# A change to a kernel

A Trainium2 kernel in Tile. Each change is traced through the code before it is run; then its result is given, and at the end why.

## The inputs

From the reference program:

~~~python
D_MODEL = 1024
BATCH = 1
SEQ = 512
DEPTH = 2
DEC_BATCH = 8
DEC_SEQ = 4
PAST_LEN = 2048
PAGE_SIZE = 128
HEAD_DIM = 64
D_MIX = D_MODEL
RET_HEADS = 6
MOBA_HEADS = 6
POOL_GROUPS = 4
RET_W = RET_HEADS * HEAD_DIM
MOBA_W = MOBA_HEADS * HEAD_DIM
POOL_W = D_MIX - RET_W - MOBA_W
POOL_GC = POOL_W // POOL_GROUPS
POOL_WINDOWS = (2, 4, 8, 16)
POOL_BUF = 15
RET_CHUNK = 128
MOBA_BLOCK = 256
MOBA_TOPK = 3
MOBA_QBLK = 32
ROPE_THETA = 10000.0
EPS = 1e-6
D_IN = 4 * RET_W + 4 * MOBA_W + 2 * POOL_W
kernel_name = "hybrid_retention_moba_pool_decode_step"
F32 = jnp.float32
_drawn_inputs = setup_inputs
def setup_inputs(seed: int = 0) -> dict:
    key = jax.random.key(seed)
    ks = jax.random.split(key, 16)
    n_pages = PAST_LEN // PAGE_SIZE
    n_pool = (DEC_BATCH * n_pages * 5) // 4
    page_table = jax.random.permutation(ks[0], n_pool)[:DEC_BATCH * n_pages].reshape(DEC_BATCH, n_pages).astype(jnp.int32)
    nrm = jax.random.normal
    return {
        "x_prompt": nrm(ks[1], (BATCH, SEQ, D_MODEL), F32),
        "x_sample": nrm(ks[2], (DEC_BATCH, DEC_SEQ, D_MODEL), F32),
        "cache_k": nrm(ks[3], (DEPTH, n_pool, PAGE_SIZE, MOBA_HEADS, HEAD_DIM), F32),
        "cache_v": nrm(ks[4], (DEPTH, n_pool, PAGE_SIZE, MOBA_HEADS, HEAD_DIM), F32),
        "state_ret": nrm(ks[5], (DEPTH, DEC_BATCH, RET_HEADS, HEAD_DIM, HEAD_DIM), F32),
        "state_pool": nrm(ks[6], (DEPTH, DEC_BATCH, POOL_BUF, POOL_W), F32),
        "page_table": page_table,
        "norm_w": 1.0 + 0.02 * nrm(ks[7], (DEPTH, D_MODEL), F32),
        "w_in": nrm(ks[8], (DEPTH, D_MODEL, D_IN), F32) * D_MODEL ** -0.5,
        "w_out": nrm(ks[9], (DEPTH, D_MIX, D_MODEL), F32) * D_MIX ** -0.5,
        "ret_gn_w": 1.0 + 0.02 * nrm(ks[10], (DEPTH, RET_W), F32),
        "q_norm_w": 1.0 + 0.02 * nrm(ks[11], (DEPTH, HEAD_DIM), F32),
        "k_norm_w": 1.0 + 0.02 * nrm(ks[12], (DEPTH, HEAD_DIM), F32),
        "pool_w": nrm(ks[13], (DEPTH, POOL_GROUPS, POOL_GC, POOL_GC), F32) * POOL_GC ** -0.5,
        "pool_b": 0.02 * nrm(ks[14], (DEPTH, POOL_GROUPS, POOL_GC), F32),
        "pool_scale": 1.0 + 0.1 * nrm(ks[15], (DEPTH, POOL_W), F32),
    }
def setup_inputs(seed=0):
    import zlib
    import numpy as np
    out = dict(_drawn_inputs(seed))
    spreads = {}
    factors = {'ret_gn_w': 5.795, 'q_norm_w': 8.0, 'k_norm_w': 8.465, 'pool_b': 7.42}
    for name, (base, spread) in spreads.items():
        noise = np.random.default_rng([zlib.crc32(name.encode()), seed]).standard_normal(out[name].shape)
        drawn = base * np.exp(spread * noise) if base else spread * noise
        out[name] = __import__('jax').numpy.asarray(drawn.astype(out[name].dtype))
    for name, factor in factors.items():
        out[name] = (out[name] * factor).astype(out[name].dtype)
    return out
~~~

## The kernel

This version passes the check below. Parts that the changes do not touch are left out, as marked.

~~~python
import math
from contextlib import ExitStack
import numpy as np
import concourse.bass as bass
import concourse.tile as tile
from concourse import mybir
from concourse._compat import with_exitstack
F32 = mybir.dt.float32
F32R = mybir.dt.float32r
I32 = mybir.dt.int32
AF = mybir.ActivationFunctionType
OP = mybir.AluOpType
AX = mybir.AxisListType.X
PSUM = bass.MemoryType.PSUM
D = 1024
SEQ = 512
NS = 32
NTOK = SEQ + NS
NB = 8
NQ = 4
H = 6
HD = 64
PAST = 2048
PAGES = 16
PAGE = 128
BLOCKS = 8
EPS = 1e-6
BIG = 1e30
PBUF = 15
UW = PBUF + SEQ + NB * (PBUF + NQ)
U0S = PBUF + SEQ
WINDOWS = (2, 4, 8, 16)
COLS = {"rq": (0, 384), "rk": (384, 384), "rv": (768, 384), "rg": (1152, 384),
        "mq": (1536, 384), "mk": (1920, 384), "mv": (2304, 384), "mg": (2688, 384),
        "pu": (3072, 256), "pg": (3328, 256)}
WIDE = ["mq", "mk", "mv", "mg", "rq", "rk", "rv", "rg", "o0", "o1"]
NARROW = ["pu", "pg", "o2"]
TOKENS = ["mq", "mv", "mk", "rq", "rv", "rk", "o0", "o1", "o2"]
OUTC = {"o0": (0, 384), "o1": (384, 384), "o2": (768, 256)}
CST = {}
def _constants():
    parts = []
    def add(name, a):
        a = np.asarray(a, np.float32).reshape(a.shape[0], -1)
        full = np.zeros((128, a.shape[1]), np.float32)
        full[:a.shape[0]] = a
        c0 = sum(p.shape[1] for p in parts)
        CST[name] = (c0, c0 + a.shape[1])
        parts.append(full)
    i128 = np.arange(128)
    add("ident", np.eye(128))
    add("causal", np.where(i128[None, :] <= i128[:, None], 0.0, -BIG))
    add("retmask", (i128[None, :] >= i128[:, None]) * 1.0)
    gam = 1.0 - 2.0 ** (-5.0 - np.arange(H, dtype=np.float64))
    ret_pos = np.zeros((128, 5))
    rope_pos = np.zeros((128, 5), np.float32)
    for t in range(4):
        ret_pos[:, t] = t * 128 + i128
# ... lines 59 to 69 left out
    add("cos", np.concatenate([cos, cos], -1))
    add("sin", np.concatenate([-sin, sin], -1))
    r = i128 % 32
    rj, rh, rq = i128 // 32, r // 4, r % 4
    add("hmask", (rh[:, None] == np.arange(H)[None, :]) * 1.0)
    tok = np.arange(NS)
    own = np.stack([((tok // 4)[None, :] == (4 * g + rj)[:, None]) & ((tok % 4)[None, :] <= rq[:, None])
                    for g in range(2)], 1)
    add("ownadd", np.where(own, 0.0, -BIG))
    add("ownmul", own * 1.0)
    add("bmask", (np.arange(96) % NS // 4)[:, None] == np.arange(NB)[None, :])
    add("lower", np.broadcast_to((np.arange(8)[None, :] < np.arange(8)[:, None])[None] * 1.0, (128, 8, 8)))
    win = np.stack([np.array(WINDOWS)[2 * f + i128 // 64] for f in range(2)], 1)
    add("rcnt", 1.0 / np.minimum(np.arange(16)[None, None, :] + 1, win[:, :, None]))
    add("rwin", 1.0 / win)
    return np.ascontiguousarray(np.concatenate(parts, 1))
_CONST = _constants()
RES = {"acc": 2, "tr": 2, "att": 2, "dec": 1, "pv": 1, "qk": 3, "t1": 2, "t2": 1, "dP": 1,
       "dPT": 1, "P": 2, "PT": 2, "whl": 5, "wraw": 4, "pk": 4, "pv_": 4, "qT": 1, "kT": 1, "kl": 1, "tv": 1, "pt": 1,
       "tabs": 1, "s2": 1, "ks": 1, "kTs": 1, "oPT": 1, "On": 1, "vst": 1, "kst": 1}
SHAPES = {"qk": 384, "t1": 384, "t2": 384, "dP": 256, "dPT": 256, "P": 512, "PT": 512,
          "wraw": 768, "pk": 768, "pv_": 768, "qT": 3072, "kT": 3072, "kl": 1536, "tv": 1536, "pt": 1536, "tabs": 768,
          "s2": UW, "ks": 384, "kTs": 96, "oPT": 128, "On": 512, "vst": 384, "kst": 384}
SP_PRIO = 2
WARM = 1
class _Plan:
    HOP = 0.12
    def __init__(self):
        self.free = {e: 0.0 for e in ("PE", "ACT", "DVE", "POOL", "SP")}
        self.dma_free = 0.0
        self.done = {}
        self.res = {k: [0.0] * n for k, n in RES.items()}
        self.tasks = []
        self.seq = 0
        self.now = 0.0
        self.engine = None
        self.stage = 0
        self.dur = 0.0
        self.late = []
    def spawn(self, gen, prio=5, at=None):
        self.seq += 1
        t = {"gen": gen, "prio": (prio, self.seq), "ready": self.now if at is None else at}
        t["want"] = next(gen)
        self.tasks.append(t)
    def use(self, engine, us):
        assert engine == self.engine, (engine, self.engine)
        self.dur += us
    def flag(self, *key, at=None):
        self.late.append(("flag", key, at))
    def put(self, name, n=1, at=None):
        self.late.append(("put", name, n, at))
    def dma(self, kb, issue=0.6):
        self.dur += issue
        self.dma_free = max(self.dma_free, self.now + issue) + kb / 350.0
        return self.dma_free + 1.9
    def _start(self, t):
        engines, keys, get = t["want"]
        at = t["ready"]
# ... lines 128 to 146 left out
    def run(self):
        while self.tasks:
            best = None
            for t in self.tasks:
                s = self._start(t)
                if s is not None and (best is None or (s[0], t["prio"]) < best[0]):
                    best = ((s[0], t["prio"]), s[1], t)
            assert best is not None, [(t["prio"], t["want"]) for t in self.tasks]
            (self.now, _), self.engine, t = best
            for name in t["want"][2]:
                r = self.res[name]
                r.remove(min(r))
            self.dur, self.late = 0.0, []
            self.stage += 1
            try:
                t["want"] = next(t["gen"])
            except StopIteration:
                self.tasks.remove(t)
            end = self.now + self.dur
            self.free[self.engine] = max(self.free[self.engine], end)
            t["ready"] = end + self.HOP
            for what, *x in self.late:
                if what == "flag":
                    self.done[x[0]] = end + self.HOP if x[1] is None else x[1]
                else:
                    self.res[x[0]] += [end + self.HOP if x[2] is None else x[2]] * x[1]
def R(engines, keys=(), get=()):
    return engines, tuple(keys), tuple(get)
class _Timed:
    def __init__(self, plan, name, eng):
        self.plan, self.name, self.eng, self.last = plan, name, eng, None
    @staticmethod
    def _span(x):
        lo = x.offset % x.ap[0][0]
        return x.tensor.name, lo, lo + sum(st * (n - 1) for st, n in x.ap[1:])
# ... lines 182 to 211 left out
def trunk(ctx, tc, depth, xp, xs, kv, sret, spool, pt, nrow, lpar, w384, w256, cst, y0,
          o_yp, o_ys, o_kp, o_vp, o_ks, o_vs, o_rp, o_rs, o_pp, o_ps):
    nc = tc.nc
    S = nc.sync
    X = _Plan()
    V, A, G = _Timed(X, "DVE", nc.vector), _Timed(X, "ACT", nc.scalar), _Timed(X, "POOL", nc.gpsimd)
    const = ctx.enter_context(tc.tile_pool(name="const", bufs=1))
    work = ctx.enter_context(tc.tile_pool(name="work", bufs=1))
    psum = ctx.enter_context(tc.tile_pool(name="psum", bufs=1, space=PSUM))
    E = mybir.EngineType
    ctx.enter_context(tc.manual_schedule(engines={E.PE, E.Activation, E.DVE, E.Pool}))
    def sb(shape, name, bufs, tag=None, dt=F32):
        return work.tile(shape, dt, name=name, tag=tag or name, bufs=bufs)
    def buf(tag):
        if tag == "whl":
            return sb([128, 2, 768], tag, RES[tag], dt=F32R)
        if tag == "kl":
            return sb([128, SHAPES[tag]], tag, RES[tag], dt=F32R)
        if tag in ("vst", "kst", "oPT"):
            return sb([96, SHAPES[tag]], tag, RES[tag], dt=F32R)
        return sb([128, SHAPES[tag]], tag, RES[tag])
    def ps(tag):
        if tag == "att":
            return psum.tile([128, 2, 512], F32, name=tag, tag=tag, bufs=1)
        return psum.tile([128, 512], F32, name=tag, tag=tag, bufs=RES[tag])
    def mm(out, lhsT, rhs, start=True, stop=True):
        nc.tensor.matmul(out, lhsT, rhs, start=start, stop=stop)
        columns = max(rhs.free_size(), lhsT.free_size()) * (4 if lhsT.dtype == F32 else 1)
        beside = out.offset >= out.ap[0][0]
        X.use("PE", 0.03 if beside else 0.002 + columns * 0.000417)
    def tr(out, in_, n):
        nc.tensor.transpose(out, in_, ident[:n, :n])
        X.use("PE", 0.107 if n > 32 else 0.06)
    def copy(out, in_):
        {"ACT": A.copy, "DVE": V.tensor_copy, "POOL": G.tensor_copy}[X.engine](out, in_)
    def add2(out, in0, in1, op):
        {"POOL": G, "DVE": V}[X.engine].tensor_tensor(out=out, in0=in0, in1=in1, op=op)
    def send(out, in_, kb, keys=(), give=None):
        def g():
            yield R("SP", keys)
            S.dma_start(out, in_)
            at = X.dma(kb)
            if give:
                X.put(give, at=at)
        X.spawn(g(), 3, X.now + X.dur + X.HOP)
    mix = const.tile([128, 8, SEQ], F32, name="mix")
    mixs = const.tile([128, 8, NS], F32, name="mixs")
    def ytile(t, c0=0, W=D):
        return mix[:, c0 // 128:(c0 + W) // 128, t * 128:(t + 1) * 128]
    def col3(x):
        return x.rearrange("p (k c) -> p k c", c=128)
    def heads(x):
        return x.rearrange("p (h e) -> p h e", h=H)
    ctile = const.tile([128, _CONST.shape[1]], F32, name="cst")
    ptt = const.tile([1, NB * PAGES], I32, name="ptt")
    def C(name):
        a, b = CST[name]
        return ctile[:, a:b]
# ... lines 270 to 276 left out
    XT = const.tile([128, 8, 2, NTOK], F32R, name="XT")
    X32 = const.tile([128, 8, NS], F32, name="X32")
    mhalf = const.tile([128, 8], F32, name="mhalf")
    qblk = const.tile([128, 3, NB, 32], F32, name="qblk")
    Sst = [const.tile([128, 3, 128], F32, name=f"Sst{i}") for i in range(2)]
    def rsq(out, x, n, rows, scale, eps=EPS):
        G.tensor_scalar(out, x, scale, eps, op0=OP.mult, op1=OP.add)
        G.tensor_tensor(out=out, in0=out, in1=mhalf[:rows, :n], op=OP.pow)
# ... lines 285 to 287 left out
    def width(n):
        return 384 if n in WIDE else 256
    def slices(n):
        return (3, 2, 1, 0) if n[0] == "o" else (0, 1, 2, 3)
    def raw_tag(ci, s_):
        return "pk" if ci == 0 and s_ > 1 else "wraw"
    def read_raw(ci, s_):
        readers[ci, s_] -= 1
        if not readers[ci, s_]:
            X.put(raw_tag(ci, s_))
    def load_weights():
        for ci, (l, n) in enumerate(chunks):
            W = width(n)
            src = w384[l, WIDE.index(n)] if n in WIDE else w256[l, NARROW.index(n)]
            for s_ in slices(n):
                tag = raw_tag(ci, s_)
                yield R("SP", (), [tag])
                raw = raws[ci, s_] = buf(tag)
                S.dma_start(raw[:, :2 * W], src[s_])
                readers[ci, s_] = 2 if n in TOKENS else 1
                X.flag("raw", ci, s_, at=X.dma(W))
                X.flag("issued", ci, s_)
    def split_weights():
        for ci, (l, n) in enumerate(chunks):
            W2 = 2 * width(n)
            for s_ in slices(n):
# ... lines 314 to 316 left out
                def low(hl=hl, W2=W2, ci=ci, s_=s_):
                    yield R("DVE|POOL")
                    add2(hl[:, 1, :W2], raws[ci, s_][:, :W2], hl[:, 0, :W2].bitcast(F32), OP.subtract)
                    read_raw(ci, s_)
                    X.flag("w", ci, s_)
                X.spawn(low(), 4, X.now + X.dur + X.HOP)
    PASSES = ((0, 0), (1, 0), (0, 1))
    KS_IN = list(range(8))
    KS_OUT = [6, 7, 4, 5, 2, 3, 0, 1]
    def tok_piece(ci, n, t, a, ks, i):
        W = width(n)
        k = ks[i]
        w0, w1 = (wt[ci, k // 2][:, lo, (k % 2) * W:(k % 2 + 1) * W] for lo in range(2))
        for j, (xl, wl) in enumerate(PASSES):
            mm(a[:, :W], XT[:, k, xl, t * 128:(t + 1) * 128], w1 if wl else w0,
               start=i == 0 and j == 0, stop=i == 7 and j == 2)
    def feat_piece(ci, n, f, half, a, ks, i):
        W = width(n)
        k = ks[i]
        n0, n1 = (0, 256) if half == 0 else (256, NTOK)
        c0 = (k % 2) * W + f * 128
        for j, (xl, wl) in enumerate(PASSES):
            mm(a[:, :n1 - n0], wt[ci, k // 2][:, wl, c0:c0 + 128], XT[:, k, xl, n0:n1],
               start=i == 0 and j == 0, stop=i == 7 and j == 2)
    def chunk(ci, outs, ks=KS_IN):
        for oi_, (piece, keys, post) in enumerate(outs):
            for i in range(0, 8, 2):
                s_ = ks[i] // 2
                yield R("PE", [("w", ci, s_)] + ([] if i else list(keys)), [] if i else ["acc"])
                if i == 0:
                    a = ps("acc")
                piece(a, ks, i)
                piece(a, ks, i + 1)
                if oi_ == len(outs) - 1:
                    X.put("whl")
            X.spawn(post(a), 1, X.now + X.dur + X.HOP)
    def sample_piece(ci, n, x, keys, post):
        half = width(n) // 2
        order_ = slices(n)
        yield R("PE", [("raw", ci, s_) for s_ in order_] + list(keys), ["dec"])
        a = ps("dec")
        for s_ in order_:
            for d in range(2):
                for m in range(2):
                    p0 = 64 * d + NS * m
                    mm(a[p0:p0 + NS, :half], x[:, 2 * s_ + d, :], raws[ci, s_][:, (2 * d + m) * half:][:, :half],
                       start=s_ == order_[0], stop=s_ == order_[3])
            read_raw(ci, s_)
        X.spawn(post(a), 1, X.now + X.dur + X.HOP)
    kvt = {}
    def load_pages(part):
        tag = ("pk", "pv_")[part]
        for l in range(depth):
            for g in range(2):
                for n in range(BLOCKS):
                    for j in range(4):
# ... lines 373 to 380 left out
                        for half in range(2):
                            S.dma_start(t_[:, half],
                                        kv[l][bass.ds(pages[2 * j + half], 1), :, part * 384:(part + 1) * 384]
                                        .rearrange("o p f -> (o p) f"))
                            X.flag("kv", l, g, n, j, part, half, at=X.dma(196, 0.56))
    def rmsnorm(l, t, L):
        rows = 128 if t < 4 else NS
        tag = ("qT", "kT", "tv", "tv", "PT")[t]
        st = sb([128, 3], "rst", 4)
        if t == 4:
            yield R("SP", [("ys", l)], ["P", "P"])
            x = [buf("P")[:rows] for _ in range(2)]
            for half in range(2):
                S.dma_start(x[half], (xs if l == 0 else y0[SEQ:, :])[:, half * 512:half * 512 + 512])
                X.flag("xs", l, at=X.dma(64))
            x = [col3(h) for h in x]
            yield R("ACT", [("xs", l)], [tag, tag])
            xn = [buf(tag)[:rows] for _ in range(2)]
            for half in range(2):
                A.activation(col3(xn[half]), x[half], AF.Square, accum_out=st[:rows, half:half + 1])
            yield R("POOL")
            G.tensor_tensor(out=st[:rows, 0:1], in0=st[:rows, 0:1], in1=st[:rows, 1:2], op=OP.add)
        else:
            x = ytile(t)
            first = l == 0 and t == 0
            yield R("ACT", [("y", 0, 0, 0) if first else ("y", l, t)], [tag])
            xn = buf(tag)[:, :D]
            xn3 = col3(xn)
            if first:
                A.activation(xn3[:, 0:4], x[:, 0:4], AF.Square, accum_out=st[:, 0:1])
# ... lines 411 to 414 left out
            else:
                A.activation(xn3, x, AF.Square, accum_out=st[:, 0:1])
                yield R("POOL")
            x, xn = [x[:, 0:4], x[:, 4:8]], [xn[:, 0:512], xn[:, 512:D]]
        rsq(st[:rows, 2:3], st[:rows, 0:1], 1, rows, 1.0 / D)
        c0 = t * 128
        left = [2]
        def turned(half):
            yield R("PE", [("cst0",)], ["tr"])
            p = ps("tr")
            for i in range(4):
                tr(p[:, i * rows:(i + 1) * rows], xn[half][:, i * 128:(i + 1) * 128], rows)
            left[0] -= 1
            if t == 4 or not left[0]:
                X.put(tag)
            pv = p[:, :4 * rows].rearrange("p (k n) -> p k n", k=4)
            ksl = slice(half * 4, half * 4 + 4)
            yield R("ACT")
            A.copy(XT[:, ksl, 0, c0:c0 + rows], pv)
            if t == 4:
                A.copy(X32[:, ksl, :], pv)
            yield R("DVE")
            V.tensor_tensor(out=XT[:, ksl, 1, c0:c0 + rows], in0=pv,
                            in1=XT[:, ksl, 0, c0:c0 + rows].bitcast(F32), op=OP.subtract)
            X.put("tr")
            X.flag("x", l, t, half)
        for half in range(2):
            if half == 0 or t == 0:
                yield R("DVE", [("row", l)])
                row = col3(L["row"][:rows])
            V.scalar_tensor_tensor(col3(xn[half]), x[half], st[:rows, 2:3], row[:, half * 4:half * 4 + 4],
                                   op0=OP.mult, op1=OP.mult)
            if t == 4:
                X.put("P")
            X.spawn(turned(half), 0, X.now + X.dur + X.HOP)
        if t == 4:
            X.flag("normed", l)
    def join_sample(a, out, W):
        half = W // 2
        yield R("ACT", (), ["t2"])
        t_ = buf("t2")
        A.copy(t_[:64, :half], a[64:128, :half])
        yield R("DVE")
        for m in range(2):
            rows = slice(NS * m, NS * m + NS)
            V.tensor_tensor(out=out[:, m * half:(m + 1) * half], in0=a[rows, :half], in1=t_[rows, :half], op=OP.add)
        X.put("t2")
        X.put("dec")
    def projected(a, dst, t, Ct, St, scale=None):
        rows = 128 if t < 4 else NS
        src = a[:, :384]
        if t == 4:
            yield from join_sample(a, dst[:NS], 384)
            src = dst[:NS]
        s3, d3 = heads(src), heads(dst[:rows])
# ... lines 470 to 480 left out
        V.tensor_tensor(out=t1, in0=s3, in1=Ct[:rows][:, None, :].to_broadcast([rows, H, HD]), op=OP.mult)
        sa = St[:rows, 0:32][:, None, :].to_broadcast([rows, H, 32])
        sb_ = St[:rows, 32:64][:, None, :].to_broadcast([rows, H, 32])
        V.tensor_tensor(out=t2[:, :, 0:32], in0=s3[:, :, 32:64], in1=sa, op=OP.mult)
        V.tensor_tensor(out=t2[:, :, 32:64], in0=s3[:, :, 0:32], in1=sb_, op=OP.mult)
# ... lines 486 to 501 left out
        V.tensor_tensor(out=d3, in0=t1, in1=scale[:, :, None].to_broadcast([rows, H, HD]), op=OP.mult)
        X.put("t1")
        X.put("t2")
    def stacked(src, dst, low):
        yield R("ACT")
        for i in range(3):
            if i != low:
                A.copy(dst[NS * i:NS * i + NS], src)
        yield R("DVE")
        V.tensor_tensor(out=dst[NS * low:NS * low + NS], in0=src, in1=dst[:NS].bitcast(F32), op=OP.subtract)
    def to_feat(src, dst, rows, keys=()):
        yield R("PE", keys, ["tr"])
        p = ps("tr")
        for i in range(3):
            tr(p[:, i * rows:(i + 1) * rows], src[:, i * 128:(i + 1) * 128], rows)
        yield R("ACT|DVE")
        copy(dst(), p[:, :3 * rows].rearrange("p (k n) -> p k n", k=3))
        X.put("tr")
    def feat_tile(L, name, tag, src, t):
        if t == 0:
            yield R("PE", (), [tag])
            L[name] = buf(tag)[:, :3 * SEQ].rearrange("p (i n) -> p i n", i=3)
            X.flag(name, id(L))
        yield from to_feat(src, lambda: L[name][:, :, t * 128:(t + 1) * 128], 128, [(name, id(L))])
# ... lines 526 to 535 left out
        p = ps("tr")
# ... lines 537 to 540 left out
        half = slice(0, 64), slice(64, 128)
# ... lines 542 to 555 left out
    def to_blocks(src, dst):
        yield R("PE", (), ["tr"])
        p = ps("tr")
        for i in range(3):
            tr(p[:, i * NS:(i + 1) * NS], src[:, i * 128:(i + 1) * 128], NS)
        yield R("ACT|DVE")
        for i in range(3):
            for h2 in range(2):
                hs = slice(64 * h2, 64 * h2 + 64)
                c0 = (2 * i + h2) * 4
                copy(dst[hs, i, :, c0:c0 + 4], p[hs, i * NS:(i + 1) * NS].rearrange("p (b q) -> p b q", b=NB))
        X.put("tr")
    def head_pick(pv_, out):
        yield R("DVE")
        V.tensor_tensor(out=heads(pv_), in0=heads(pv_), in1=hmb, op=OP.mult)
        V.tensor_reduce(out=out(), in_=pv_.rearrange("p (h e) -> p e h", h=H), axis=AX, op=OP.add)
        X.put("pv")
    def to_mix(o_, mul, keys=()):
        yield R("PE", keys, ["tr"])
        p = ps("tr")
        tr(p[:64, :128], o_, 128)
        yield R("DVE")
        for h2 in range(2):
            mul(p[:64, :128].rearrange("e (j h q) -> e h j q", j=4, h=8)[:, h2:6:2], slice(64 * h2, 64 * h2 + 64))
        X.put("tr")
# ... lines 581 to 583 left out
        st = sb([128, 3, H, 2], "gst", 3)
# ... lines 585 to 588 left out
        def scaled(by, op):
            o3 = on[:, :n * HD].rearrange("p (h e) -> p h e", h=n)
            V.tensor_tensor(out=o3, in0=o3, in1=by.to_broadcast([128, n, HD]), op=op)
        if n == 1:
            yield R("POOL")
            rsq(st[:, 1, :n, 0], st[:, 0, :n, 1], n, 128, 1.0)
            yield R("DVE")
            V.tensor_scalar(on, on, st[:, 0, 0, 0:1], st[:, 1, 0, 0:1], op0=OP.subtract, op1=OP.mult)
            return
        key = ("gn", X.stage)
        def deviation():
            yield R("POOL")
            rsq(st[:, 1, :n, 0], st[:, 0, :n, 1], n, 128, 1.0)
            X.flag(*key)
        X.spawn(deviation(), 1, X.now + X.dur + X.HOP)
        yield R("DVE")
        scaled(st[:, 0, :n, 0:1], OP.subtract)
        yield R("DVE", [key])
        scaled(st[:, 1, :n, 0:1], OP.mult)
    def layer(l):
        ci = l * len(order)
        L = {}
        def parameters():
            yield R("SP" if l else "ACT", (), ["pt"])
            rowp = L["rowp"] = buf("pt")
            if l:
                L["row"] = rowp[:, :D]
                S.dma_start(rowp[:, :D], nrow[l:l + 1, :D].to_broadcast([128, D]))
                X.flag("row", l, at=X.dma(512))
            else:
                nc.scalar.dma_start(rowp[0:1, :D], nrow[l:l + 1, :D])
                X.use("ACT", 0.06)
                X.flag("row1", at=X.now + 2.2)
                X.spawn(spread_row(), 0)
            X.flag("rowp issued", l)
            yield R("SP", [("cst1 issued",)])
            S.dma_start(rowp[:, D:D + 256], nrow[l:l + 1, D:].to_broadcast([128, 256]))
            X.flag("rowq", l, at=X.dma(128))
            yield from tables(0)
            yield from tables(1)
            yield R("DVE", [("normed", l)])
            X.put("pt")
        def spread_row():
            yield R("POOL")
            ones = L["rowp"][0:1, D + 256:D + 384]
            G.memset(ones, 1.0)
            yield R("PE", [("row1",)], ["att", "att"])
            a = ps("att")
            for i in range(2):
                mm(a[:, i], ones, L["rowp"][0:1, i * 512:(i + 1) * 512])
            L["row"] = a.rearrange("p i n -> p (i n)")
            X.flag("row", l)
            yield R("DVE", [("normed", l)])
            X.put("att", 2)
        def scales():
            yield R("SP", [("rowq", l)])
            par = L["par"] = sb([128, 7 + 256], "par", 1)
            S.dma_start(par, lpar[l])
            X.flag("par", l, at=X.dma(132))
            yield R("DVE", [("par", l)])
            gnw = L["gnw"] = sb([128, 3], "gnw", 1)
            V.tensor_scalar(gnw, par[:, 0:3], 0.5, None, op0=OP.mult)
            psc = L["psc"] = sb([128, 4], "psc", 1)
            V.tensor_scalar(psc[:, 0:2], par[:, 5:7], 0.5, None, op0=OP.mult)
            V.tensor_tensor(out=psc[:, 2:4], in0=psc[:, 0:2], in1=par[:, 3:5], op=OP.mult)
            X.flag("consts", l)
        def tables(i):
            yield R("DVE", [("rowq", l), ("cst1",)], ["tabs"])
            tabs = L["tabs", i] = buf("tabs")[:, :10 * HD].rearrange("p (j t e) -> p j t e", j=2, t=5)
            for j, base in enumerate((cos, sin)):
                c0 = D + 128 * i + 64 * j
                V.scalar_tensor_tensor(tabs[:, j], base, (0.125, 1.0)[i],
                                       L["rowp"][:, c0:c0 + 64][:, None, :].to_broadcast([128, 5, HD]),
                                       op0=OP.mult, op1=OP.mult)
            X.flag("tabs", l, i)
        def row_max(src, g, col):
            V.tensor_reduce(out=L["stat"][g][:, 0, col:col + 1], in_=src, axis=AX, op=OP.max, negate=True)
        def row_exp(P, src, g, col):
            st = L["stat"][g]
            A.activation(P, src, AF.Exp, bias=st[:, 0, col:col + 1], accum_out=st[:, 1, col:col + 1])
        def unit(g, n):
            keys = [[("kv", l, g, n, j, part, half) for j in range(4) for half in range(2)] for part in range(2)]
            yield R("PE", keys[0] + [("qblk", l)], ["dec"])
            a = ps("dec")
            for i in range(3):
                for j in range(4):
                    mm(a[32 * j:32 * j + 32, :256].rearrange("p (h n) -> p h n", h=2), qblk[:, i, 4 * g + j, :],
                       kvt[l, g, n, j, 0][:, :, i * 128:(i + 1) * 128], start=i == 0, stop=i == 2)
            X.put("pk", 4)
# ... lines 678 to 680 left out
            P, PT = buf("dP"), buf("dPT")
            row_exp(P, a[:, :256], g, n)
            A.activation(PT, a[:, :256], AF.Copy, accum_out=L["stat"][g][:, 2, n:n + 1])
            X.put("dec")
            yield R("PE", (), ["tr"])
            p = ps("tr")
# ... lines 687 to 691 left out
            X.put("tr")
            yield R("PE", keys[1] + ([("comb", l, 0)] if g else []), ["pv"])
            o_ = ps("pv")
            for i in range(2):
                for j in range(4):
                    mm(o_[32 * j:32 * j + 32, :384], PT[:, i * 128 + 32 * j:i * 128 + 32 * j + 32],
                       kvt[l, g, n, j, 1][:, i, :], start=i == 0, stop=i == 1)
            X.put("pv_", 4)
            X.put("dPT")
            def out():
                if ("On", g) not in L:
                    L["On", g] = sb([128, 8, HD], "On", 1)
                return L["On", g][:, n, :]
            yield from head_pick(o_[:, :384], out)
            X.flag("unit", l, g, n)
        def own_unit(g):
            yield R("PE", [("kTs", l), ("qblk", l)], ["dec"])
            a = ps("dec")
            for i in range(3):
                for j in range(4):
                    mm(a[32 * j:32 * j + 32, :NS], qblk[:, i, 4 * g + j, :], L["kTs"][:, i, :],
                       start=i == 0, stop=i == 2)
            if g:
# ... lines 715 to 717 left out
            V.tensor_tensor(out=s_, in0=a[:, :NS], in1=C("ownadd")[:, g * NS:(g + 1) * NS], op=OP.add)
            X.put("dec")
            row_max(s_, g, 8)
            yield R("ACT", (), ["dP"])
            P = buf("dP")[:, :NS]
            row_exp(P, s_, g, 8)
            yield R("PE", (), ["tr"])
            p = ps("tr")
# ... lines 726 to 728 left out
            PT = buf("oPT")
            yield from stacked(p[:NS, :128], PT, 2)
            X.put("tr")
            yield R("PE", [("vst", l)], ["pv"])
            o_ = ps("pv")
            mm(o_[:, :384], PT, L["vst"])
            X.put("oPT")
            yield from head_pick(o_[:, :384], lambda: L["own"][g])
            X.flag("own", l, g)
        def own_units():
            for g in range(2):
                yield from own_unit(g)
            X.put("vst")
        def combine(g):
# ... lines 743 to 770 left out
            V.tensor_tensor(out=On, in0=On, in1=c_[:, 2, 0:8, None].to_broadcast([128, 8, HD]), op=OP.mult)
            o_ = sb([128, HD], "row", 2)
            V.tensor_reduce(out=o_, in_=On.rearrange("p n e -> p e n"), axis=AX, op=OP.add)
            X.flag("comb", l, g)
            V.scalar_tensor_tensor(o_, L["own"][g], c_[:, 2, 8:9], o_, op0=OP.mult, op1=OP.add)
            def mul(p, hs):
                m_ = mixs[hs, 3:6, 16 * g:16 * g + 16].rearrange("p k (j q) -> p k j q", j=4)
                V.tensor_tensor(out=m_, in0=p, in1=m_, op=OP.mult)
            yield from to_mix(o_, mul, [("mg", l, f, 1) for f in range(3)])
            X.flag("dec", l, g)
        def post_mq(t):
            def f(a):
# ... lines 783 to 792 left out
                else:
                    L["own"] = [sb([128, HD], "own", 2) for _ in range(2)]
                    L["stat"] = [sb([128, 4, 9], "stat", 2) for _ in range(2)]
                    yield from to_blocks(q_[:NS], qblk)
                    X.put("qk")
                    X.flag("qblk", l)
                    for g in range(2):
                        for n in range(BLOCKS):
# ... lines 801 to 803 left out
        def stack(vs):
            yield R("ACT", (), ["vst"])
            L["vst"] = buf("vst")
            yield from stacked(vs[:NS, :384], L["vst"], 1)
            X.flag("vst", l)
# ... lines 809 to 856 left out
        def attention(qi, i):
# ... lines 858 to 860 left out
            a = ps("att")
# ... lines 862 to 872 left out
            def head(h2):
                yield R("ACT", (), ["P"])
                P = buf("P")[:, :n]
# ... lines 876 to 885 left out
                p = ps("tr")
# ... lines 887 to 897 left out
            o_ = ps("pv")
# ... lines 899 to 916 left out
        def useg(f):
            return L["U"][:, f, U0S:].rearrange("p (b n) -> p b n", b=NB)
        def start_pool():
            yield R("SP", (), ["t2", "pt"])
            hist = buf("t2")[:, :2 * NB * PBUF].rearrange("p (f n) -> p f n", f=2)
            U = L["U"] = buf("pt")[:, :2 * UW].rearrange("p (f n) -> p f n", f=2)
            S.dma_start(hist, spool[l].rearrange("f p n -> p f n"))
            X.flag("hist", l, at=X.dma(120))
            yield R("DVE", [("hist", l)])
            V.memset(U[:, :, 0:PBUF], 0.0)
            for f in range(2):
                V.tensor_copy(useg(f)[:, :, 0:PBUF], hist[:, f].rearrange("p (b n) -> p b n", b=NB))
            X.put("t2")
            X.flag("U", l)
        def post_pu(f, half):
            def g(a):
                n0 = 256 * half
                yield R("ACT|DVE", [("U", l)])
                copy(L["U"][:, f, PBUF + n0:PBUF + n0 + 256], a[:, :256])
                if half:
                    copy(useg(f)[:, :, PBUF:], a[:, 256:256 + NS].rearrange("p (b q) -> p b q", b=NB))
                X.put("acc")
                if half:
                    X.spawn(pool(f), 2, X.now + X.dur + X.HOP)
                    if f == 1:
                        X.spawn(pool_state(), 3, X.now + X.dur + X.HOP)
            return g
        def pool_state():
            yield R("ACT", (), ["t2"])
            hout = buf("t2")[:, :2 * NB * PBUF].rearrange("p (f b n) -> p f b n", f=2, b=NB)
            for f in range(2):
                A.copy(hout[:, f], useg(f)[:, :, NQ:])
            yield R("SP")
            S.dma_start(o_ps[l].rearrange("f p n -> p f n"), hout.rearrange("p f b n -> p f (b n)"))
            X.put("t2", at=X.dma(120))
            yield R("SP")
            S.dma_start(o_pp[l].rearrange("f p n -> p f n"), L["U"][:, :, SEQ:SEQ + PBUF])
            X.flag("poolout", l, at=X.dma(60))
# ... lines 955 to 987 left out
                a = ps("dec")
# ... lines 989 to 1080 left out
        def load_state():
            yield R("SP", (), ["pt"])
            L["S0"] = buf("pt").rearrange("p (i b e) -> p i b e", i=3, b=NB)
            S.dma_start(L["S0"], sret[l].rearrange("i p (b e) -> p i b e", b=NB))
            X.flag("S0", l, at=X.dma(786))
# ... lines 1086 to 1088 left out
            u_ = ps("pv")
# ... lines 1090 to 1120 left out
            a = ps("att")
# ... lines 1122 to 1133 left out
            o_ = ps("pv")
# ... lines 1135 to 1149 left out
            p = ps("tr")
# ... lines 1151 to 1162 left out
        def ret_sample():
            rqblk = L["rqblk"]
            for g in range(2):
                yield R("PE", [("rqs", l)], ["dec"])
                a = ps("dec")
# ... lines 1168 to 1176 left out
                p = ps("tr")
# ... lines 1178 to 1184 left out
                x_ = ps("dec")
                for i in range(3):
                    for j in range(4):
                        mm(x_[32 * j:32 * j + 32, :HD], rqblk[:, i, 4 * g + j, :], S0[:, i, 4 * g + j, :],
                           start=i == 0, stop=i == 2)
                if g:
                    X.put("tabs")
                    X.put("kTs")
                yield R("ACT")
                xc = sb([128, HD], "row", 2)
                A.copy(xc, x_[:, :HD])
                X.put("dec")
                yield R("PE", [("rvs", l)], ["pv"])
                o_ = ps("pv")
                mm(o_[:, :384], at, L["rvst"])
                X.put("oPT")
                on = sb([128, HD], "row", 2)
                yield from head_pick(o_[:, :384], lambda: on)
                V.tensor_tensor(out=on, in0=on, in1=xc, op=OP.add)
                yield from group_norm(on, 1)
                def mul(p, hs):
                    V.tensor_tensor(out=mixs[hs, 0:3, 16 * g:16 * g + 16].rearrange("p k (j q) -> p k j q", j=4),
                                    in0=p, in1=L["gnw"][hs, :, None, None].to_broadcast([64, 3, 4, 4]), op=OP.mult)
                yield from to_mix(on, mul)
            X.flag("rets", l)
            for h in range(H):
# ... lines 1211 to 1214 left out
                add2(ve.bitcast(F32R).rearrange("p (b e) -> p b e", b=NB),
                     L["rvst"][:, None, h * 64:(h + 1) * 64].bitcast(F32).to_broadcast([96, NB, HD]),
                     C("bmask")[:96, :, None].to_broadcast([96, NB, HD]), OP.mult)
                yield R("PE", [("kst", l)], ["pv"])
                o_ = ps("pv")
                mm(o_, L["kst"][:, i * 128:(i + 1) * 128], ve.bitcast(F32R))
                X.put("s2")
                yield R("DVE")
                s_ = S0[hs, i].rearrange("p b e -> p (b e)")
                V.tensor_tensor(out=s_, in0=s_, in1=o_[hs, :], op=OP.add)
                X.put("pv")
                yield R("ACT")
                A.mul(s_, s_, C("gsam")[hs, i:i + 1])
# ... lines 1228 to 1230 left out
            S.dma_start(o_rs[l].rearrange("i p f -> p i f"), S0.rearrange("p i b e -> p i (b e)"))
            X.put("pt", at=X.dma(786))
        def split_mix(t):
            c0 = t * 128
# ... lines 1235 to 1246 left out
        def residual():
            for name in ("o0", "o1", "o2"):
                c0, W = OUTC[name]
                for t in (0, 4, 1, 2, 3):
# ... lines 1251 to 1257 left out
                    S.dma_start(res[:rows, :W], src)
                    X.flag("res", l, name, t, at=X.dma(W * rows / 256))
        def post_out(name, t):
            c0, W = OUTC[name]
            rows = 128 if t < 4 else NS
            got = [("res", l, name, t)]
            def f(a):
                if t < 4:
                    yield R("DVE", got)
                    res = L["res", name, t]
                    out = ytile(t, c0, W)
                    V.tensor_tensor(out=out, in0=col3(a[:, :W]), in1=col3(res[:, :W]), op=OP.add)
                    X.put("acc")
                else:
# ... lines 1272 to 1278 left out
                if t == 4:
                    yield R("SP")
                    S.dma_start(o_ys[:, c0:c0 + W] if l == depth - 1 else y0[SEQ:, c0:c0 + W], z_)
                    at = X.dma(48)
                    X.put("t1", at=at)
                    if name == "o2":
                        X.flag("ys", l + 1, at=at)
                elif l == depth - 1:
                    send(col3(o_yp[t * 128:t * 128 + 128, c0:c0 + W]), out, W / 2)
                elif name == "o2":
                    X.flag("y", l + 1, t)
                    send(col3(y0[t * 128:t * 128 + rows, :]), ytile(t), 512)
            return f
        def dense():
            c = lambda n: ci + order.index(n)
            feat = lambda n, f, h: (lambda a, ks, i: feat_piece(c(n), n, f, h, a, ks, i))
            halves = [(f, h) for f in range(3) for h in range(2)]
            def tokens(n, post, keys=lambda t: [], ks=KS_IN):
                piece = lambda t: (lambda a, ks, i: tok_piece(c(n), n, t, a, ks, i))
                return chunk(c(n), [(piece(t), keys(t), post(t)) for t in range(4)], ks)
            seen4 = [("x", l, 4, 0), ("x", l, 4, 1)]
            mixed = [("dec", l, g) for g in range(2)] + [(n, l, f, 1) for n, m in (("pg", 2), ("rg", 3)) for f in range(m)]
            for n, post, x, keys in (("mq", post_mq, X32, seen4), ("mv", post_mv, X32, seen4),
                                     ("mk", post_mk, X32, seen4), ("rq", post_rq, X32, [("pool", l, 1)]),
                                     ("rv", post_rv, X32, []), ("rk", post_rk, X32, []),
                                     ("o0", lambda t: post_out("o0", t), mixs, mixed),
                                     ("o1", lambda t: post_out("o1", t), mixs, mixed),
                                     ("o2", lambda t: post_out("o2", t), mixs, mixed)):
                X.spawn(sample_piece(c(n), n, x, keys, post(4)), SP_PRIO)
            yield from tokens("mq", post_mq, lambda t: [("x", l, t, 0), ("x", l, t, 1)])
            yield from tokens("mv", post_mv)
            yield from tokens("mk", post_mk)
            X.spawn(start_pool(), 2)
            yield from chunk(c("pu"), [(feat("pu", f, h), [], post_pu(f, h)) for f, h in halves[:4]])
            yield from chunk(c("pg"), [(feat("pg", f, h), [], post_gate(6 + f, h, False, [("pool", l, f)],
                                                                        ("pg", l, f, h))) for f, h in halves[:4]])
            seen = lambda f, h: [("mixm", l, qi, f) for qi in (2 * h, 2 * h + 1)]
            yield from chunk(c("mg"), [(feat("mg", f, h), [], post_gate(3 + f, h, True, seen(f, h), ("mg", l, f, h)))
                                       for h in range(2) for f in range(3)])
            yield from tokens("rq", post_rq)
            yield from tokens("rv", post_rv)
            yield from tokens("rk", post_rk)
            for t in range(4):
                X.spawn(split_mix(t), 3)
            ret_of = lambda h: [("retc", l, t) for t in (2 * h, 2 * h + 1)] + ([("rets", l)] if h else [])
            def rg():
                for x in chunk(c("rg"), [(feat("rg", f, h), [], post_gate(f, h, False, ret_of(h), ("rg", l, f, h)))
                                         for h in range(2) for f in range(3)]):
                    yield x
                    if not hasattr(rg, "n"):
                        rg.n = 0
                    rg.n += 1
                    if rg.n == 12:
                        X.flag("rgmm", l, 0)
                    if rg.n == 24:
                        X.flag("rgmm", l, 1)
            X.spawn(residual(), 2)
            yield from rg()
            if l + 1 < depth:
                layers[l + 1]["begin"]()
            for n in ("o0", "o1", "o2"):
                yield from tokens(n, lambda t: post_out(n, t), lambda t: [("mix", l, t)], KS_OUT)
        def begin():
            X.spawn(parameters(), 2)
            X.spawn(scales(), 6)
            for t in range(5):
                X.spawn(rmsnorm(l, t, L), 0)
        return {"dense": dense, "begin": begin, "L": L}
    def start():
        layers[0]["begin"]()
        yield R("SP")
        for i in range(2):
            S.dma_start(ytile(0, 512 * i, 512), col3(xp[0:128, 512 * i:512 * i + 512]))
            X.flag("y", 0, 0, i, at=X.dma(256))
        i0, i1 = CST["ident"]
        yield R("SP", [("rowp issued", 0)])
        S.dma_start(ctile[:, i0:i1], cst[:, i0:i1])
        X.flag("cst0", at=X.dma(64))
        X.spawn(load_weights(), 3)
        X.spawn(split_weights(), 4)
        X.spawn(start2(), 2)
        X.spawn(load_pages(0), 5)
        X.spawn(load_pages(1), 5)
    def clear():
        yield R("POOL")
        G.memset(qblk, 0.0)
        X.flag("zeros")
        G.memset(mhalf, -0.5)
        for s_ in Sst:
            G.memset(s_, 0.0)
    def warm():
        yield R("PE", [("zeros",)], ["pv"])
        o_ = ps("pv")
        for _ in range(WARM):
            mm(o_[:, :384], qblk[:, 0, 0:4, :].rearrange("p b r -> p (b r)"),
               qblk[:, 0:2].rearrange("p i b r -> p (i b r)")[:, :384])
        X.put("pv")
    def start2():
        for t in range(1, 4):
            yield R("SP", [("issued", 0, 1 if t == 1 else 3)])
            S.dma_start(ytile(t), col3(xp[t * 128:(t + 1) * 128]))
            X.flag("y", 0, t, at=X.dma(512))
            if t == 2:
                X.flag("ys", 0)
                yield R("SP")
                i0, i1 = CST["ident"]
                S.dma_start(ctile[:, i1:], cst[:, i1:])
                X.flag("cst1", at=X.dma(_CONST.shape[1] / 2))
                X.flag("cst1 issued")
        yield R("SP")
        S.dma_start(ptt, pt)
        X.flag("ptt", at=X.dma(1))
    layers = [layer(l) for l in range(depth)]
    def dense():
        for l in range(depth):
            yield from layers[l]["dense"]()
    X.spawn(start(), 0)
    X.spawn(clear(), 0)
    X.spawn(warm(), 0)
    X.spawn(dense(), 9)
    X.run()
def _layout(inputs):
    g = lambda n: np.asarray(inputs[n])
    f32 = np.float32
    w_in, w_out = g("w_in"), g("w_out")
    L = w_in.shape[0]
    def chunk(name):
        if name in COLS:
            c, w = COLS[name]
            m = w_in[:, :, c:c + w]
        else:
            c, w = OUTC[name]
            m = w_out[:, :, c:c + w]
        return m.reshape(L, 4, 2, 128, w).transpose(0, 1, 3, 2, 4).reshape(L, 4, 128, 2 * w)
    ck, cv = g("cache_k"), g("cache_v")
    P = ck.shape[1]
    kv = np.empty((L, P, 128, 768), f32)
    kv[..., :384].reshape(L, P, 128, 3, 128)[...] = ck.reshape(L, P, PAGE, 3, 128).transpose(0, 1, 4, 3, 2)
    kv[..., 384:] = cv.reshape(L, P, PAGE, 384)
    qn, kn = g("q_norm_w"), g("k_norm_w")
    sw = lambda w: np.concatenate([w[:, 32:], w[:, :32]], 1)
    nrow = np.concatenate([g("norm_w"), qn, sw(qn), kn, sw(kn)], 1)
    lpar = np.zeros((L, 128, 7 + 256), f32)
    lpar[:, :, 0:3] = g("ret_gn_w").reshape(L, 3, 128).transpose(0, 2, 1)
    lpar[:, :, 3:5] = g("pool_b").reshape(L, 2, 128).transpose(0, 2, 1)
    lpar[:, :, 5:7] = g("pool_scale").reshape(L, 2, 128).transpose(0, 2, 1)
    pw = g("pool_w")
    for f in range(2):
        for s in range(2):
            lpar[:, 64 * s:64 * s + 64, 7 + f * 128 + 64 * s:7 + f * 128 + 64 * s + 64] = pw[:, 2 * f + s]
    sr = g("state_ret").reshape(L, NB, 3, 128, HD).transpose(0, 2, 3, 1, 4).reshape(L, 3, 128, NB * HD)
    sp = g("state_pool").reshape(L, NB, PBUF, 2, 128).transpose(0, 3, 4, 1, 2).reshape(L, 2, 128, NB * PBUF)
    out = {"xp": g("x_prompt").reshape(SEQ, D), "xs": g("x_sample").reshape(NS, D), "kv": kv, "sret": sr,
           "spool": sp, "pt": g("page_table").reshape(2, 4, BLOCKS, 2).transpose(0, 2, 1, 3).reshape(1, -1), "nrow": nrow, "lpar": lpar,
           "w384": np.stack([chunk(n) for n in WIDE], 1), "w256": np.stack([chunk(n) for n in NARROW], 1),
           "cst": _CONST}
    return {k: np.ascontiguousarray(v) for k, v in out.items()}
def _out_shapes(L):
    return {"yp": (SEQ, D), "ys": (NS, D), "kp": (L, SEQ, 384), "vp": (L, SEQ, 384), "ks": (L, NS, 384),
            "vs": (L, NS, 384), "rp": (L, 384, HD), "rs": (L, 3, 128, NB * HD), "pp": (L, 2, 128, PBUF),
            "ps": (L, 2, 128, NB * PBUF)}
def _results(r, L):
    a = lambda n: np.asarray(r[n])
    return (a("yp").reshape(1, SEQ, D), a("ys").reshape(NB, NQ, D),
            a("kp").reshape(L, 1, SEQ, H, HD), a("vp").reshape(L, 1, SEQ, H, HD),
            a("ks").reshape(L, NB, NQ, H, HD), a("vs").reshape(L, NB, NQ, H, HD),
            a("rp").reshape(L, 1, H, HD, HD),
            np.ascontiguousarray(a("rs").reshape(L, 3, 128, NB, HD).transpose(0, 3, 1, 2, 4)).reshape(L, NB, H, HD, HD),
            np.ascontiguousarray(a("pp").transpose(0, 3, 1, 2)).reshape(L, 1, PBUF, 256),
            np.ascontiguousarray(a("ps").reshape(L, 2, 128, NB, PBUF).transpose(0, 3, 4, 1, 2)).reshape(L, NB, PBUF, 256))
def _program(nc, arrays, depth):
    a = {n: nc.dram_tensor(n, v.shape, mybir.dt.from_np(v.dtype), kind="ExternalInput").ap()
         for n, v in arrays.items()}
    y0 = nc.dram_tensor("y0", (NTOK, D), F32, kind="Internal").ap()
    o = {n: nc.dram_tensor("o_" + n, s, F32, kind="ExternalOutput").ap() for n, s in _out_shapes(depth).items()}
    with tile.TileContext(nc) as tc:
        trunk(tc, depth, a["xp"], a["xs"], a["kv"], a["sret"], a["spool"], a["pt"], a["nrow"], a["lpar"],
              a["w384"], a["w256"], a["cst"], y0, o["yp"], o["ys"], o["kp"], o["vp"], o["ks"], o["vs"],
              o["rp"], o["rs"], o["pp"], o["ps"])
def kernel(**inputs):
    import concourse.bacc as bacc
    from concourse.bass_utils import run_bass_kernel_spmd
    arrays = _layout(inputs)
    depth = arrays["w384"].shape[0]
    nc = bacc.Bacc("TRN2", target_bir_lowering=False, num_devices=1)
    _program(nc, arrays, depth)
    r = run_bass_kernel_spmd(nc, [arrays], core_ids=[0]).results[0]
    return _results({n: r["o_" + n] for n in _out_shapes(depth)}, depth)
~~~

## The check

Each version is built for the chip and then run in the instruction-level simulator with its race detector on. The run must end, and the outputs must be finite and agree with the reference within bounds. A version can fail by a data race, a semaphore race, a deadlock, NaN or inf, wrong values, a read of memory that it has not written, or a refusal by the build. The simulator fills memory that was never written with NaN and refuses most reads of bytes that still belong to an earlier tile. Tile gives a tile its slot at its first write; tiles of one tag take their slots in the order in which the code first writes them, while other ready work may be reordered; a deadlock over slots is found when the kernel is built.

## Change 1, to the kernel above

~~~diff
--- before.py
+++ after.py
@@ -91,7 +91,6 @@
           "wraw": 768, "pk": 768, "pv_": 768, "qT": 3072, "kT": 3072, "kl": 1536, "tv": 1536, "pt": 1536, "tabs": 768,
           "s2": UW, "ks": 384, "kTs": 96, "oPT": 128, "On": 512, "vst": 384, "kst": 384}
 SP_PRIO = 2
-WARM = 1
 class _Plan:
     HOP = 0.12
     def __init__(self):
@@ -440,9 +439,8 @@
             X.flag("x", l, t, half)
         for half in range(2):
             if half == 0 or t == 0:
-                yield R("DVE", [("row", l)])
-                row = col3(L["row"][:rows])
-            V.scalar_tensor_tensor(col3(xn[half]), x[half], st[:rows, 2:3], row[:, half * 4:half * 4 + 4],
+                yield R("DVE", [("row", l, half)] + ([("row", l, 1)] if t else []))
+            V.scalar_tensor_tensor(col3(xn[half]), x[half], st[:rows, 2:3], col3(L["row"][half][:rows]),
                                    op0=OP.mult, op1=OP.mult)
             if t == 4:
                 X.put("P")
@@ -612,9 +610,11 @@
             yield R("SP" if l else "ACT", (), ["pt"])
             rowp = L["rowp"] = buf("pt")
             if l:
-                L["row"] = rowp[:, :D]
+                L["row"] = [rowp[:, :512], rowp[:, 512:D]]
                 S.dma_start(rowp[:, :D], nrow[l:l + 1, :D].to_broadcast([128, D]))
-                X.flag("row", l, at=X.dma(512))
+                at = X.dma(512)
+                for i in range(2):
+                    X.flag("row", l, i, at=at)
             else:
                 nc.scalar.dma_start(rowp[0:1, :D], nrow[l:l + 1, :D])
                 X.use("ACT", 0.06)
@@ -632,14 +632,16 @@
             yield R("POOL")
             ones = L["rowp"][0:1, D + 256:D + 384]
             G.memset(ones, 1.0)
-            yield R("PE", [("row1",)], ["att", "att"])
-            a = ps("att")
-            for i in range(2):
-                mm(a[:, i], ones, L["rowp"][0:1, i * 512:(i + 1) * 512])
-            L["row"] = a.rearrange("p i n -> p (i n)")
-            X.flag("row", l)
+            L["row"] = []
+            for i, tag in enumerate(("pv", "dec")):
+                yield R("PE", [("row1",)], [tag])
+                a = ps(tag)
+                mm(a, ones, L["rowp"][0:1, i * 512:(i + 1) * 512])
+                L["row"].append(a)
+                X.flag("row", l, i)
             yield R("DVE", [("normed", l)])
-            X.put("att", 2)
+            X.put("pv")
+            X.put("dec")
         def scales():
             yield R("SP", [("rowq", l)])
             par = L["par"] = sb([128, 7 + 256], "par", 1)
@@ -1366,13 +1368,6 @@
         G.memset(mhalf, -0.5)
         for s_ in Sst:
             G.memset(s_, 0.0)
-    def warm():
-        yield R("PE", [("zeros",)], ["pv"])
-        o_ = ps("pv")
-        for _ in range(WARM):
-            mm(o_[:, :384], qblk[:, 0, 0:4, :].rearrange("p b r -> p (b r)"),
-               qblk[:, 0:2].rearrange("p i b r -> p (i b r)")[:, :384])
-        X.put("pv")
     def start2():
         for t in range(1, 4):
             yield R("SP", [("issued", 0, 1 if t == 1 else 3)])
@@ -1394,7 +1389,6 @@
             yield from layers[l]["dense"]()
     X.spawn(start(), 0)
     X.spawn(clear(), 0)
-    X.spawn(warm(), 0)
     X.spawn(dense(), 9)
     X.run()
 def _layout(inputs):
~~~

### Trace

1. The hunks in order.
 - `WARM = 1` goes.
 - `rmsnorm` reads the norm row as `L["row"][half]`, a list of two 512-column pieces, with keys `("row", l, 0)` and `("row", l, 1)`.
 - `parameters` for l ≥ 1 makes two slices of `rowp` and sets two flags from one DMA.
 - `spread_row` (layer 0) stops using the `att` tile of two banks and takes one `pv` bank and one `dec` bank, with both put back after `("normed", l)`.
 - `warm()` and its spawn go; it was a matmul on zeros into `pv`.

2. Names. `WARM` is printed in its definition and in `warm` only, and both go. `("zeros",)` is still flagged by `clear`; a flag without a printed waiter does no harm. `qblk` keeps its memset. The warm matmul's output was never read, so no data is lost.

3. Keys and trips of `rmsnorm`.
 - t=0, half 0: the wait is `("row", l, 0)`, and index 0 was appended before `X.flag("row", l, 0)`.
 - t=0, half 1: the test `t == 0` yields again, on `("row", l, 1)`.
 - t=2: one yield at half 0 with both keys, then both halves run in that stage.
 - t=4: the same, with `[:rows]` = 32 partitions.
 - No printed line still waits for the two-part key `("row", l)`; both setters are replaced.

4. Shapes. A `pv` or `dec` tile is [128, 512] F32, which is one 2 KiB bank. `col3(...)` makes [rows, 4, 128], matching `x[half]` (four k-slices) and `col3(xn[half])`. Before, `row[:, half * 4:half * 4 + 4]` chose the same four. For l=1, `rowp[:, :512]` and `rowp[:, 512:D]` are the same bytes as before. Values are unchanged.

5. Operand rules. `mm(a, ones, L["rowp"][0:1, ...])` has K=1, M=128, N=512, one bank, with start and stop both set, so every element is overwritten. The Trainium skill allows a VectorE instruction only one tensor input from PSUM. Here `x[half]` is SBUF (`mix` or a `P` tile), and only the row is PSUM. Passing the tile itself as `out` also occurs in `mm(o_, L["kst"]...)`. Legal.

6. Who writes the inputs of the new matmuls? `ones` is written by `G.memset` in the previous stage of the same generator, and row 0 by the ACT-issued DMA flagged `row1`. Both are accesses to the `rowp` tile that Tile orders. The two matmuls write all 128 partitions and 512 columns of each bank before `rmsnorm` reads. Nothing is unwritten.

7. Space. Banks: acc 2 + tr 2 + att 2 + dec 1 + pv 1 = 8, unchanged. The two pieces live in separate banks, so DVE may read piece 0 while TensorE writes piece 1. The skill names the collision per bank, so this pair is clear.

8. Can the plan stall on `pv` and `dec`? The holders wait for `("normed", 0)`, set by `rmsnorm` t=4. Its printed needs are `ys`, two `P`, two `PT`, `xs` and both row flags. Neither `pv` nor `dec` is among them. `turned` needs `tr` and `cst0`. So the planner itself has no cycle.

9. Is release at `normed` early enough? `normed` comes from t=4 only, while t=3 also reads both pieces. Before, the bank pair was `att`, whose next printed taker is `attention`, which comes after the mq projections of all token tiles. Now `dec` is next wanted by `sample_piece` for mq, whose keys are raw weights and `("x", 0, 4, ...)`. That does not involve t=3.

10. Planned times by hand, with `dma` as printed and engine costs estimated.
 - On an estimate that leaves out `_start`, SP issues y0 halves, ident, raw 0 and 1, y1, raw 2 and 3, y2 (which sets `ys`), one raw slice, then two xs loads at about 6.6.
 - On the same estimate, next come cst1, one raw slice, rowq and y3 at about 9.6.
 - Summing kilobytes over 350 and adding 1.9 gives xs at about 13.2 and y3 at about 18.
 - For t=4: squares to 14.5, POOL to 15.3, DVE to 16.8, transposes and copies giving `x` at about 18.2.
 - For t=3: square 18 to 19.1, POOL to 19.5, row reads from about 19.6.
 So the new `dec` tile's first matmul (18.2 to 19.1) is probably emitted before the old `dec` tile's last read.

11. What does that order do? Tile's release of the old tile depends on all its accessors, t=3's reads included, so the first mq sample matmul must wait on TensorE for that DVE read. This is not a race or a stale read, because slot reuse waits for release. The question is whether the read can need TensorE work queued behind that matmul.

12. Test for a cycle. t=3 needs y3, its ACT square, POOL and a `tv` slot. The slot is freed by t=2's transposes: y2 arrives at about 11.7, so those run near 14 to 15, ahead of the sample matmul. ACT and DVE work that depends on the sample piece begins only after it ends. Its length is 4 slices × (0.322 + 3 × 0.03) ≈ 1.65, so `join_sample` is placed on ACT at about 20, and on DVE later still. t=3's square starts on ACT near 18 and its DVE read near 19.6, both earlier in their queues. TensorE work emitted after the sample piece cannot feed anything started before about 19.8. The wait therefore resolves into a stall, with no cycle on these estimates. The margin is a few tenths on DVE and near 2 on ACT; `_start` and the engine costs are left out, so it is not exact.

13. `pv`: its next printed takers are decode units and attention. The decode units need `qblk`, set by mq's sample post after `join_sample`, so they follow t=3's read by a further margin.

14. The sample pieces of rv and rk carry only raw keys, but their raw slices come many chunks later through four `wraw` slots, which are freed only as earlier chunks are read. They cannot seize `dec` before t=4.

15. Weighing. Shapes, values, operands and flags close. The riskiest access is t=3's read of the `dec` piece after the planner has given `dec` away. Tile's release on all accessors keeps it correct, and step 12 closes the cycle by queue order, with a modest margin. If that margin is wrong, a build-time slot deadlock comes first. The forecast is a pass, with deadlock as the main alternative.

Verdict before the run: it passes the check (chance of passing: 60 in 100).

### Result

The version passed the check.

## Why change 1 passed

A near version deadlocked:

~~~text
DeadlockException: Deadlock detected!
Tile whl_4126 (needed by I-4127, InstTensorCopy from kernel.py::209) is waiting for a slot of tag 'whl' (without tag= or offset=, a tile's tag is its name) of pool 'work' (bufs=5); all of that tag's slots are held by whl_3316, whl_3659, whl_3689, whl_3712, whl_3729.
Tile pv_4104 (needed by I-4105, InstMatmult from kernel.py::238) is waiting for a slot of tag 'pv' (without tag= or offset=, a tile's tag is its name) of pool 'psum' (bufs=1); all of that tag's slots are held by pv_4022.
[cut]
~~~

From that version to this one:

~~~diff
--- before.py
+++ after.py
@@ -92,5 +92,4 @@
           "s2": UW, "ks": 384, "kTs": 96, "oPT": 128, "On": 512, "vst": 384, "kst": 384}
 SP_PRIO = 2
-WARM = 0
 class _Plan:
     HOP = 0.12
@@ -1370,11 +1369,4 @@
         for s_ in Sst:
             G.memset(s_, 0.0)
-    def warm():
-        yield R("PE", [("zeros",)], ["tr"])
-        o_ = ps("pv")
-        for _ in range(WARM):
-            mm(o_[:, :384], qblk[:, 0, 0:4, :].rearrange("p b r -> p (b r)"),
-               qblk[:, 0:2].rearrange("p i b r -> p (i b r)")[:, :384])
-        X.put("pv")
     def start2():
         for t in range(1, 4):
@@ -1398,5 +1390,4 @@
     X.spawn(start(), 0)
     X.spawn(clear(), 0)
-    X.spawn(warm(), 0)
     X.spawn(dense(), 9)
     X.run()
~~~

The weak place is the planner's slot count. The code sets the rule: `RES` starts `pv` at one slot and `tr` at two, a `get` list removes credits, and `X.put` returns them. For these tags `ps(tag)` asks Tile for tiles with `bufs=RES[tag]`. Every credit must therefore be returned under the tag it was taken from.

In this version `spread_row` takes `pv` and `dec` through `yield R("PE", [("row1",)], [tag])`. It returns them with `X.put("pv")` and `X.put("dec")`. The removal of `warm` takes its get and its put out together, so `pv` stays at one credit.

The near version kept a `warm` that got `["tr"]` but ended in `X.put("pv")`. That leaves two `pv` credits for one bank and one `tr` credit for two. The planner could then order a second `pv` use before the work that frees the first. The message fits: `pv_4104`, needed by `InstMatmult`, waits while `pv_4022` holds the only slot. The wait on `whl_4126` is likely the other part of the cycle; the message is cut.

The release of the row pieces is safe too. `normed` comes from t=4, and if t=3 still reads, Tile holds the new `dec` tile until those reads end. The passing build shows that this wait closes no cycle.

On a chip. No chip run of this version is shown, and a pass in the simulator leaves that open.

The trace in hindsight. The forecast was right. Steps 8 to 13 decided it: the holders of `pv` and `dec` wait on nothing that needs those tags, and a late t=3 read gives a stall, not a cycle. The trace noted that both tags are "both put back" but never recounted the credits that leave with `warm`, the balance the near version broke. Steps 10 and 12 rest on estimated times, with `_start` and the engine costs left out; the pass settles that no slot cycle arises, not the times themselves. The count of 4 × (0.322 + 3 × 0.03), about 1.65, holds.

To carry over. When a change moves or removes a task in a kernel that plans its own slot credits, match each `get` with a `put` of the same tag and count, including tasks that write no tile. Then check that a tile released on one reader's flag cannot block work its other readers need.
